# A change to a kernel

A Trainium2 kernel in raw Bass. Each change is traced through the code before it is run; then its result is given, and at the end why.

## The inputs

From the reference program:

~~~python
D_MODEL = 1024
BATCH = 1
SEQ = 512
DEPTH = 2
DEC_BATCH = 1
DEC_SEQ = 32
PAST_LEN = 512
CHUNK = 64
Q_BLOCK = 128
N_EVEN = (DEPTH + 1) // 2
N_ODD = DEPTH // 2
A_WIDTH = D_MODEL // 2
A_QK_DIM = 64
A_V_DIM = 2 * A_QK_DIM
A_HEADS = A_WIDTH // A_V_DIM
B_WIDTH = D_MODEL // 2
B_DK = 128
B_HEADS = B_WIDTH // B_DK
B_DV = B_WIDTH // B_HEADS
C_WIDTH = D_MODEL
C_DK = 128
C_DV = 128
C_HEADS = C_WIDTH // C_DK
CONV_W = 4
D_FF = 2816
EVEN_PROJ = 3 * A_WIDTH + 4 * B_WIDTH
ODD_PROJ = 4 * C_WIDTH + 2 * C_HEADS
NORM_EPS = 1e-6
DIFF_NORM_EPS = 1e-5
kernel_name = 'hybrid_streaming_encoder_step'
~~~

The reference program's inputs, by name, type and shape:

~~~text
x_prompt: float32 [1, 512, 1024]
x_sample: float32 [1, 32, 1024]
cache_attn_k: float32 [1, 1, 512, 4, 2, 64]
cache_attn_v: float32 [1, 1, 512, 4, 128]
state_hgrn: float32 [1, 1, 4, 128, 128]
state_delta: float32 [1, 1, 8, 128, 128]
cache_conv: float32 [1, 1, 3, 3072]
ffn1_norm: float32 [2, 1024]
ffn1_w_in: float32 [2, 1024, 5632]
ffn1_w_out: float32 [2, 2816, 1024]
mix_norm: float32 [2, 1024]
ffn2_norm: float32 [2, 1024]
ffn2_w_in: float32 [2, 1024, 5632]
ffn2_w_out: float32 [2, 2816, 1024]
even_w_in: float32 [1, 1024, 3584]
diff_lambda: float32 [1, 4, 64]
diff_norm: float32 [1, 128]
hgrn_lb_logits: float32 [2, 512]
hgrn_norm: float32 [1, 128]
even_w_out: float32 [1, 1024, 1024]
odd_w_in: float32 [1, 1024, 4112]
conv_w: float32 [1, 4, 3072]
delta_A_log: float32 [1, 8]
delta_dt_bias: float32 [1, 8]
delta_norm: float32 [1, 128]
odd_w_out: float32 [1, 1024, 1024]
final_norm: float32 [1024]
~~~

## The kernel

This version passes the check below. Parts that the changes do not touch are left out, as marked.

~~~python
import math
from contextlib import ExitStack
import numpy as np
import concourse.bass as bass
from concourse import mybir
F32 = mybir.dt.float32
F32R = mybir.dt.float32r
I32 = mybir.dt.int32
ACT = mybir.ActivationFunctionType
ALU = mybir.AluOpType
AX_X = mybir.AxisListType.X
ds = bass.ds
P = 128
D = 1024
KT = D // P
SEQ = 512
DEC = 32
T = SEQ + DEC
TOKENS = (slice(0, 288), slice(288, T))
PCOLS = (slice(224, 512), slice(0, T - 288))
# ... lines 21 to 34 left out
HEADS = 4
# ... lines 36 to 47 left out
        self.sem = ctx.enter_context(nc.semaphore(name))
        self.credit = credit
    def at(self, count):
        value = count + self.credit
        return max(value, 0) if isinstance(value, int) else value
# ... lines 53 to 56 left out
        self.sem, self.credit = sem, credit
# ... lines 58 to 94 left out
class Overlay:
    def __init__(self, nc, start, end):
        self.nc, self.at, self.end = nc, start, end
    def buf(self, name, shape, dt=F32):
        size = 4 * int(np.prod(shape[1:]))
        where = self.at
        self.at += (size + 31) // 32 * 32
        assert self.at <= self.end, f"{name}: {self.at - self.end} bytes too many"
        return self.nc.alloc_sbuf_tensor_at(name, shape, dt, offset=where)
# ... lines 104 to 106 left out
def build(nc, ctx, io):
    def sb(name, shape, dt=F32):
        return ctx.enter_context(nc.sbuf_tensor(name, shape, dt))
# ... lines 110 to 117 left out
    x = sb("x", [P, KT, T])
    raw = [sb(f"raw{s}", [P, KT, UW]) for s in range(2)]
    wh = [sb("wh0", [P, KT, UW], F32R)]
    wl = [sb("wl0", [P, KT, UW], F32R)]
    rstd = sb("rstd", [P, T])
    sq = [sb(f"sq{s}", [P, T]) for s in range(2)]
    ident = sb("ident", [P, P])
    ones = sb("ones", [P, P])
    COLS = 7 * KT + 7 * 24 + 8 + 3
    cols = sb("cols", [P, COLS])
# ... lines 128 to 134 stand in the diff
    conv_col = lambda ch, r: cols[:, ds(7 * KT + ch * 7 + r, 1)]
    LB = 7 * KT + 7 * 24
    G3 = LB + 8
    def rows_split(dve, row, done):
# ... lines 139 to 145 stand in the diff
    def two(ap):
        return ap.rearrange("p (a b) -> p a b", a=2)
    top = nc.sbuf_usable_end
    base = Overlay(nc, (nc.sbuf_base + 31) // 32 * 32, top)
    sample_at = Overlay(nc, base.at, top)
# ... lines 151 to 157 stand in the diff
    xl = base.buf("xl", [P, KT, T], F32R)
    norm_end = base.at
    arena = Overlay(nc, base.at, top)
    load = Overlay(nc, arena.at, top)
# ... lines 162 to 170 left out
    ffn = Overlay(nc, arena.at, top)
    hh = ffn.buf("hh", [P, KT, T], F32R)
    hl = ffn.buf("hl", [P, KT, T], F32R)
    bop_at = Overlay(nc, ffn.at, top)
# ... lines 175 to 178 left out
    wsum_at = [Overlay(nc, arena.at + half_tiles, top), Overlay(nc, arena.at + 3 * half_tiles, top)]
    wsum_first = [w.buf(f"wsum_first{i}", [P, 4, KH, P]) for i, w in enumerate(wsum_at)]
    sum_at = Overlay(nc, norm_at.at, norm_end)
    wsum = [sum_at.buf(f"wsum{i}", [P, 4, KH, P]) for i in range(2)]
    comb_at = Overlay(nc, norm_at.at + KT * T * 4, norm_end)
    m1c, m5c, u2c, u3c = ([comb_at.buf(f"{name}{i}", [P, TH]) for i in range(2)] for name in ("m1c", "m5c", "u2c", "u3c"))
    mixer = Overlay(nc, arena.at, top)
    mixh = mixer.buf("mixh", [P, KT, T], F32R)
    mixl = mixer.buf("mixl", [P, KT, T], F32R)
    av = Overlay(nc, arena.at, mixer.at)
# ... lines 189 to 202 left out
    smax = [av.buf(f"smax{s}", [P, 8]) for s in range(2)]
    hv = Overlay(nc, mixer.at, top)
    att = hv.buf("att", [P, 12, T])
# ... lines 206 to 217 stand in the diff
    hq = [chain_at[a].buf(f"hq{a}", [P, HEADS, DEC if a == NB else BLK]) for a in range(NB + 1)]
    htot = [chain_at[a].buf(f"htot{a}", [P, HEADS * (DEC if a == NB else BLK)]) for a in range(NB + 1)]
    hs = [chain_at[a].buf(f"hs{a}", [P, HEADS, BLK]) for a in range(NB + 1)]
# ... lines 221 to 224 left out
    hsum = hw2.buf("hsum", [P, NB + 1, HEADS])
    hroot = hw2.buf("hroot", [P, NB + 1, HEADS])
    dv = Overlay(nc, mixer.at, top)
# ... lines 228 to 234 stand in the diff
    gcol = dv.buf("gcol", [P, NB + 1, 8])
    ngamc = dv.buf("ngamc", [P, NB + 1, 8])
    betac = dv.buf("betac", [P, NB + 1, 8])
    nexpa = dv.buf("nexpa", [P, 8])
    sgate = dv.buf("sgate", [P, 2])
    sngam = dv.buf("sngam", [P, 2])
    shead = dv.buf("shead", [P, HEADS])
    dv_in = Overlay(nc, dv.at, top)
    pre = [dv_in.buf(f"pre{s}", [P, PADT]) for s in range(2)]
    cacc = [dv_in.buf(f"cacc{s}", [P, PADT - 3]) for s in range(2)]
    dv_blk = Overlay(nc, dv.at, top)
    dm = Overlay(nc, arena.at + KT * T * 4, mixer.at)
# ... lines 247 to 249 left out
    gate_at = Overlay(nc, arena.at, top)
    dgate = gate_at.buf("dgate", [P, KT, T])
    side = Overlay(nc, dm.at, mixer.at)
    l2q = [side.buf(f"l2q{s}", [P, T], F32R) for s in range(4)]
    low_at = Overlay(nc, arena.at, arena.at + KT * T * 4)
# ... lines 255 to 264 stand in the diff
    egam = both(dw_, "egam")
    dW = both(dw_, "dW")
    dBT = both(dw_, "dBT")
# ... lines 268 to 285 left out
    odd_lo = Overlay(nc, mixer.at, top)
    dlo = odd_lo.buf("dlo", [P, KT, T], F32R)
    kcoef = [dw_.buf(f"kcoef{g}", [P, HEADS]) for g in range(2)]
    final = Overlay(nc, arena.at, top)
    yout = [final.buf(f"yout{s}", [P, D]) for s in range(5)]
    final_n = Overlay(nc, norm_at.at, norm_end)
# ... lines 292 to 357 left out
    an_rms = sig("an_rms")
# ... lines 359 to 365 left out
    hg_prep = sig("hg_prep")
# ... lines 367 to 394 left out
    ab_gain = sig("ab_gain")
    ab_psum = sig("ab_psum")
    ab_row = sig("ab_row")
# ... lines 398 to 475 left out
        def __init__(self, f, at, kind, pair, s=0, part=0):
# ... lines 477 to 540 left out
    def split_lo(dve, u, slot, kt=KT):
        dve.wait_ge(hi_done.sem, hi_done.at(u + 1))
        nc.vector.tensor_tensor(wl[slot][:, 0:kt, :], raw[slot][:, 0:kt, :], wh[slot][:, 0:kt, :].bitcast(F32),
                                ALU.subtract).then_inc(lo_done.sem, 1)
# ... lines 545 to 559 left out
    def feed_act(act, n, m, par, products=True):
        act.wait_ge(x_ready.sem, x_ready.at(8 * n + m + 1))
        set_apart(act)
        if products:
            nc.scalar.activation(tile(xh, m), tile(x, m), ACT.Copy, scale=gain_of(n, m)).then_inc(xh_ready.sem, 1)
        act.wait_ge(ssq_done.sem, ssq_done.at(8 * n + m - 1))
        set_apart(act)
        nc.scalar.activation(sq[par][:], tile(x, m), ACT.Square).then_inc(sq_ready.sem, 1)
    def feed_dve(dve, n, m):
        dve.wait_ge(xh_ready.sem, xh_ready.at(8 * n + m + 1))
        nc.vector.scalar_tensor_tensor(out=tile(xl, m), in0=tile(x, m), scalar=gain_of(n, m),
                                       in1=tile(xh, m).bitcast(F32), op0=ALU.mult,
                                       op1=ALU.subtract).then_inc(xl_ready.sem, 1)
    def feed_pool(pool, n):
        for m in range(KT):
            pool.wait_ge(sq_ready.sem, sq_ready.at(8 * n + m + 1))
            set_apart(pool)
            if m == 0:
                nc.gpsimd.tensor_copy(ssq[:], sq[0][:]).then_inc(ssq_done.sem, 1)
            else:
                pool.wait_ge(ssq_done.sem, ssq_done.at(8 * n + m))
                set_apart(pool)
                nc.gpsimd.tensor_tensor(ssq[:], ssq[:], sq[m % 2][:], ALU.add).then_inc(ssq_done.sem, 1)
# ... lines 583 to 590 left out
    def stats_act(act, n):
        act.wait_ge(ssq_psum.sem, ssq_psum.at(n + 1))
        nc.scalar.activation(two(ssq[:]), halves(3), ACT.Sqrt, scale=1.0 / D, bias=eps[:, 0:1]).then_inc(rms_ready.sem, 1)
    def stats_dve(dve, n):
        dve.wait_ge(rms_ready.sem, rms_ready.at(n + 1))
        nc.vector.reciprocal(rstd[:], ssq[:]).then_inc(rstd_ready.sem, 1)
# ... lines 597 to 636 left out
    def op_split_lo(dve, u, i):
# ... lines 638 to 640 left out
        nc.vector.tensor_tensor(lo[:, 0:nk, :], op_source(u, i), hi[:, 0:nk, :].bitcast(F32), ALU.subtract).then_inc(op_lo.sem, 1)
# ... lines 642 to 787 left out
    def hidden_hi(act, u, c, done):
        act.wait_ge(h_made.sem, h_made.at(2 * FJ * u.f + 2 * u.pair + done))
        nc.scalar.activation(hh[:, (2 * u.pair + c) % KT, :], sq[c][:], ACT.Copy).then_inc(hh_ready.sem, 1)
    def hidden_lo(dve, u, c, done):
        m = (2 * u.pair + c) % KT
        dve.wait_ge(hh_ready.sem, hh_ready.at(2 * FJ * u.f + 2 * u.pair + done))
        nc.vector.tensor_tensor(hl[:, m, :], sq[c][:], hh[:, m, :].bitcast(F32), ALU.subtract).then_inc(hl_ready.sem, 1)
# ... lines 795 to 802 left out
    def bop_split_lo(dve, f, i):
# ... lines 804 to 806 left out
        nc.vector.tensor_tensor(bop[:, o, :, :], bopf[:, o, :, :], bop[:, 7 + o, :, :].bitcast(F32),
                                ALU.subtract).then_inc(bop_lo.sem, 1)
    def bop_normed(dve, f, n, k):
        first = 6 if k < KH else 4
        nc.vector.scalar_tensor_tensor(out=bopf[:, first:first + 2, k % KH, :], in0=two(x[:, k, :]), scalar=gain(n, k),
                                       in1=two(rstd[:]), op0=ALU.mult, op1=ALU.mult).then_inc(bop_norm.sem, 1)
# ... lines 813 to 847 left out
    def ffn_lead_pool(pool, f, n):
        pool.wait_ge(rstd_ready.sem, rstd_ready.at(n + 1))
        def gate(j, c):
            pool.wait_ge(gate_silu.sem, gate_silu.at(2 * LEAD_PAIRS * f + 2 * j + c + 1))
            nc.gpsimd.tensor_tensor(gbuf[c][:], gbuf[c][:], rstd[:], ALU.mult).then_inc(gate_rstd.sem, 1)
# ... lines 853 to 856 left out
    def weight_sum_dve(dve, u, k):
# ... lines 858 to 863 left out
        elif k == 1:
            dve.wait_ge(sum_made.sem, sum_made.at(4 * s + 1))
            nc.vector.tensor_tensor(out[:, 1, :, :], out[:, 0, :, :], block_raw(u, 0, 0), ALU.subtract).then_inc(sum_made.sem, 1)
        elif k == 2:
            dve.wait_ge(sum_made.sem, sum_made.at(4 * s + 2))
            nc.vector.tensor_tensor(out[:, 2, :, :], block_raw(u, 0, 1), out[:, 1, :, :], ALU.subtract).then_inc(sum_made.sem, 1)
        else:
            nc.vector.tensor_tensor(out[:, 3, :, :], block_raw(u, 0, 0), block_raw(u, 1, 0), ALU.subtract).then_inc(sum_made.sem, 1)
    def lead_product(dve, u, c):
# ... lines 873 to 876 left out
        nc.vector.tensor_tensor(two(sq[c][:]), halves(2 + c), two(gbuf[c][:]), ALU.mult).then_inc(h_made.sem, 1)
    def ffn_lead_dve(dve, f, n):
        g0, units, c0 = 2 * LEAD_PAIRS * f, ffns[f], U_FFN[f]
        def gate(j, c):
# ... lines 881 to 887 left out
            nc.vector.tensor_tensor(two(gbuf[c][:]), halves(c), two(rstd[:]), ALU.mult).then_inc(gate_scaled.sem, 1)
        def token_sum(out, a, b, done, needs):
            dve.wait_ge(bop_norm.sem, bop_norm.at(8 * f + done))
            if needs:
                dve.wait_ge(bop_sum.sem, bop_sum.at(4 * f + needs))
            nc.vector.tensor_tensor(bopf[:, out, :, :], bopf[:, a, :, :], bopf[:, b, :, :], ALU.subtract).then_inc(bop_sum.sem, 1)
# ... lines 894 to 1007 left out
    def tail_dve(dve, u):
        if u.kind == "seven" and u.s == 1:
            dve.wait_ge(op_used.sem, op_used.at(u.op + 7))
            dve.wait_ge(block_silu.sem, block_silu.at(3 * (u.seven // 2) + 1))
            nc.vector.tensor_tensor(sq[1][:, 0:TH], ps[:, 1, 0:TH], gbuf[1][:, 0:TH], ALU.mult).then_inc(h_made.sem, 1)
# ... lines 1013 to 1021 left out
    def ffn_seven_dve(dve, u):
        before, pair, outs, side = ffns[u.f][u.at - 1], u.seven // 2, outs_before[u.seven], u.seven % 2
# ... lines 1024 to 1052 left out
        if u.s == 1:
            dve.wait_ge(block_silu.sem, block_silu.at(3 * pair + 3))
            dve.wait_ge(block_out.sem, block_out.at(outs + 2))
            nc.vector.tensor_tensor(sq[1][:, TH:T], sq[1][:, TH:T], gbuf[1][:, TH:T], ALU.mult).then_inc(block_out.sem, 1)
# ... lines 1057 to 1059 left out
        if u.s == 1:
            dve.wait_ge(block_out.sem, block_out.at(outs + 4))
            nc.vector.tensor_tensor(sq[0][:], sq[0][:], gbuf[0][:], ALU.mult).then_inc(h_made.sem, 1)
    def ffn_mid_dve(dve, u):
        before, v = ffns[u.f][u.at - 1], ffns[u.f][u.at + 1]
# ... lines 1065 to 1089 left out
        before = ffns[f][u.at - 1]
# ... lines 1091 to 1177 left out
    def out_dve(dve, u0, o, parts, n, scale, end, split_made=False):
        final = end
        def pair(jj, q, end):
# ... lines 1181 to 1184 left out
            for c in range(2):
# ... lines 1186 to 1190 left out
                nc.vector.scalar_tensor_tensor(out=two(tile(x, m)), in0=halves(2 * q + c), scalar=scale,
                                               in1=two(tile(x, m)), op0=ALU.mult, op1=ALU.add).then_inc(x_ready.sem, 1)
# ... lines 1193 to 1265 left out
    def att_act_steps(act, h):
# ... lines 1267 to 1270 left out
        def exps(b):
# ... lines 1272 to 1276 left out
            for m in range(2):
                ins = nc.scalar.activation(sc[b % 2][:, m, 0:width(b)], sc[b % 2][:, m, 0:width(b)], ACT.Exp, scale=0.125,
                                           bias=smax[b % 2][:, 2 + m:3 + m], accum_out=smax[b % 2][:, 4 + m:5 + m])
# ... lines 1280 to 1288 left out
        def first():
# ... lines 1290 to 1293 left out
            nc.scalar.activation(qdec[64:P, DEC:2 * DEC], att[64:P, h, SEQ:T], ACT.Copy).then_inc(qd_ready.sem, 1)
# ... lines 1295 to 1309 left out
        def second():
# ... lines 1311 to 1315 left out
            nc.scalar.activation(att[:, h, 0:SEQ], ps[:, 7, :], ACT.Copy).then_inc(o_copied.sem, 1)
            copy_pt(4)
            act.wait_ge(tr_psum.sem, tr_psum.at(TR * h + TR))
            nc.scalar.activation(att[:, h, SEQ:T], ps[:, 6, 0:DEC], ACT.Copy).then_inc(tr_copied.sem, 1)
            act.wait_ge(tr_copied.sem, tr_copied.at(TR * h + TR))
            act.wait_ge(o_copied.sem, o_copied.at(h + 1))
            nc.scalar.activation(att[:, 4 + h, :], att[:, h, :], ACT.Square).then_inc(an_sq.sem, 1)
# ... lines 1323 to 1394 left out
    def att_pe_steps(pe, h):
# ... lines 1396 to 1409 left out
        def sample_kv():
            bank6(2)
            nc.tensor.transpose(ps[0:DEC, 6, 0:P], ks[:, SEQ:T], ident[:])
            nc.tensor.transpose(ps[0:DEC, 6, P:2 * P], vs[:, SEQ:T], ident[:]).then_inc(tr_psum.sem, 1)
# ... lines 1414 to 1419 left out
        def scores(b):
# ... lines 1421 to 1427 left out
            for m in range(2):
                ins = nc.tensor.matmul(ps[:, 4 + m, 0:width(b)], att[64 * m:64 * m + 64, h, b * P:(b + 1) * P],
                                       att[64 * m:64 * m + 64, 4 + h, 0:width(b)], start=True, stop=True)
            ins.then_inc(sc_psum.sem, 1)
        def transpose_p(b):
            pe.wait_ge(p_ready.sem, p_ready.at(5 * h + b + 1))
            bank6(4 + b)
            if b == NB:
                for kb in range(NB):
                    nc.tensor.transpose(ps[:, 6, kb * 2 * DEC:(kb + 1) * 2 * DEC], scd[:, kb * P:(kb + 1) * P], ident[0:64, 0:64])
                nc.tensor.transpose(ps[0:DEC, 6, NB * 2 * DEC:(NB + 1) * 2 * DEC], scd[:, PAST:PAST + DEC],
                                    ident[0:64, 0:64]).then_inc(tr_psum.sem, 1)
                return
            for kb in range(b + 1):
                ins = nc.tensor.transpose(ps[:, 6, kb * P:(kb + 1) * P], sc[b % 2][:, 0, kb * P:(kb + 1) * P], ident[:])
# ... lines 1443 to 1497 left out
        return step
    def even_proj_pe(pe, n):
# ... lines 1500 to 1509 stand in the diff
                pe.wait_ge(an_inv.sem, an_inv.at(3))
                pe.wait_ge(tr_copied.sem, tr_copied.at(TR * HEADS))
                pe.wait_ge(o_copied.sem, o_copied.at(HEADS))
# ... lines 1513 to 1519 stand in the diff
        for j in range(14):
            pe.wait_ge(lo_done.sem, lo_done.at(U_EVEN + j + 1))
# ... lines 1522 to 1544 left out
    def even_proj_act(act, n):
# ... lines 1546 to 1550 left out
        for j in range(14):
            split_hi(act, U_EVEN + j + 1, (j + 1) % 2)
            if j == 0:
                stats_act(act, n)
            if FIRST <= j < FIRST + 2 * HEADS:
# ... lines 1556 to 1562 stand in the diff
                nc.scalar.activation(hlb[:, 4:8], hlb[:, 0:4], ACT.Sigmoid).then_inc(hg_gate.sem, 1)
                act.wait_ge(proj_out.sem, proj_out.at(pos(19) + 1))
                nc.scalar.activation(hb[:, 4:8, :], hb[:, 4:8, :], ACT.Sigmoid).then_inc(hg_gate.sem, 1)
            if j == FIRST + 9:
                for h in range(HEADS):
                    act.wait_ge(an_mul.sem, an_mul.at(h + 1))
                    nc.scalar.activation(mixh[:, h, :], att[:, 8 + h, :], ACT.Copy, scale=lamv[:, 6:7]).then_inc(an_hi.sem, 1)
# ... lines 1570 to 1574 left out
    def even_proj_dve(dve, n):
        def evac(tp):
            even_tile_done(dve, tp)
            nc.vector.tensor_tensor(two(even_dst(tp)), halves(tp % 2), two(rstd[:]), ALU.mult).then_inc(proj_out.sem, 1)
        def norm_mul(h):
            dve.wait_ge(an_wide.sem, an_wide.at(h + 1))
            nc.vector.tensor_tensor(two(att[:, 8 + h, :]), halves(3 - h % 2), two(att[:, h, :]), ALU.mult).then_inc(an_mul.sem, 1)
        def norm_lo(h):
            dve.wait_ge(an_hi.sem, an_hi.at(h + 1))
            nc.vector.scalar_tensor_tensor(out=mixl[:, h, :], in0=att[:, 8 + h, :], scalar=lamv[:, 6:7],
                                           in1=mixh[:, h, :].bitcast(F32), op0=ALU.mult, op1=ALU.subtract).then_inc(att_mixed.sem, 1)
        nc.vector.memset(asel[:], 0.0).then_inc(hg_prep.sem, 1)
# ... lines 1587 to 1593 stand in the diff
                stats_dve(dve, n)
                dve.wait_ge(rstd_ready.sem, rstd_ready.at(n + 1))
                nc.vector.memset(row_parts[:].bitcast(F32), 0.0)
# ... lines 1597 to 1606 left out
        dve.wait_ge(an_rms.sem, an_rms.at(1))
        nc.vector.reciprocal(an_row, an_row).then_inc(an_inv.sem, 1)
        dve.wait_ge(an_inv.sem, an_inv.at(1))
        rows_split(dve, an_row, an_inv)
# ... lines 1611 to 1627 left out
        nc.vector.tensor_scalar(hlb[:, 8:12], hlb[:, 4:8], -1.0, 1.0, ALU.mult, ALU.add).then_inc(hg_prep.sem, 1)
        dve.wait_ge(hg_prep.sem, hg_prep.at(3))
        for h in range(HEADS):
            nc.vector.tensor_scalar(hb[:, 4 + h, :], hb[:, 4 + h, :], hlb[:, 8 + h:9 + h], hlb[:, 4 + h:5 + h],
                                    ALU.mult, ALU.add).then_inc(hg_prep.sem, 1)
        evac(2 * j)
        for h in range(HEADS):
            dve.wait_ge(hg_prep.sem, hg_prep.at(4 + h))
            nc.vector.tensor_scalar(kbuf[:, h, :], hb[:, 4 + h, :], -1.0, 1.0, ALU.mult, ALU.add).then_inc(hg_prep.sem, 1)
# ... lines 1637 to 1643 left out
    class HChain:
# ... lines 1645 to 1664 left out
        def halves(self, buf, half):
            return buf.rearrange("p h (x two f) -> p h x two f", two=2, f=half)
# ... lines 1667 to 1672 left out
    def hgrn_pool(pool):
        pool.wait_ge(hg_prep.sem, hg_prep.at(3 + 2 * HEADS))
# ... lines 1675 to 1687 left out
    def hgrn_act(act):
# ... lines 1689 to 1700 left out
        def root(hg):
            act.wait_ge(hg_sum.sem, hg_sum.at(hg.turn))
            nc.scalar.activation(hroot[0:hg.n, hg.a, :], hsum[0:hg.n, hg.a, :], ACT.Sqrt, scale=1.0 / P,
                                 bias=eps[0:hg.n, 0:1]).then_inc(hg_root.sem, 1)
        def high(hg):
            act.wait_ge(hg_og.sem, hg_og.at(hg.turn))
            nc.scalar.activation(hg.tokens(mixh, 4), hq[hg.a][:], ACT.Copy, scale=HGAIN).then_inc(hg_hi.sem, 1)
# ... lines 1708 to 1725 left out
    def hgrn_dve(dve):
# ... lines 1727 to 1731 left out
        for hg in hchains:
            dve.wait_ge(hg_dg.sem, hg_dg.at(hg.a + 1))
            nc.vector.tensor_tensor(hs[hg.a][0:hg.n, :, 0:hg.n], hg.bank(hg.a, hg.n),
                                    ident[0:hg.n, 0:hg.n].unsqueeze(1).broadcast_to([hg.n, HEADS, hg.n]), ALU.mult).then_inc(hg_s0.sem, 1)
        for l, hg in hgrn_levels():
# ... lines 1737 to 1742 left out
            if n == BLK:
                out = hs[hg.a][0:n].rearrange("p h (x two f) -> p (h x) two f", two=2, f=half)[:, :, 1, :]
                nc.vector.copy_predicated(out, mask.rearrange("p h (x f) -> p (h x) f", f=half),
                                          scores.rearrange("p h (x two f) -> p (h x) two f", two=2, f=half)[:, :, 1, :]).then_inc(hg_s.sem, 1)
# ... lines 1747 to 1760 left out
        def state(k, hg, old, new, bank):
            if old is not None:
# ... lines 1763 to 1766 left out
                nc.vector.tensor_tensor(new[:], old[:], hg.total(hg.levels).broadcast_to([P, HEADS, P]), ALU.mult).then_inc(hg_half.sem, 1)
# ... lines 1768 to 1776 left out
        def scale(hg):
# ... lines 1778 to 1785 left out
        def low(hg):
            dve.wait_ge(hg_hi.sem, hg_hi.at(hg.turn))
            nc.vector.scalar_tensor_tensor(out=hg.tokens(mixl, 4), in0=hq[hg.a][:], scalar=HGAIN,
                                           in1=hg.tokens(mixh, 4).bitcast(F32), op0=ALU.mult, op1=ALU.subtract).then_inc(hg_lo.sem, 1)
# ... lines 1790 to 1817 left out
    def hgrn_pe(pe):
        pe.wait_ge(proj_out.sem, proj_out.at(28))
        pe.wait_ge(an_mul.sem, an_mul.at(HEADS))
        pe.wait_ge(hg_prep.sem, hg_prep.at(3 + 2 * HEADS))
# ... lines 1822 to 1880 left out
    def hgrn_between(pe, c, done):
        if done:
# ... lines 1883 to 1885 left out
    def hgrn_turns(pe, c):
        for a in H_ORDER[0:2] if c == 0 else H_ORDER[2:]:
# ... lines 1888 to 1892 left out
            for h in range(HEADS):
                ins = nc.tensor.transpose(hg.bank(turn_bank(hg), hg.n, P)[:, h, :], hg.rows()[:, h, :], ident[0:hg.n, 0:hg.n])
# ... lines 1895 to 1897 left out
    TOK0 = [b * P for b in range(NB)] + [T - P]
# ... lines 1899 to 1901 left out
    def side_banks(p):
        return 3 - p % 2
    def odd_proj_pe(pe, n):
# ... lines 1905 to 1914 left out
        def sums(v):
            for i in (2 * v, 2 * v + 1):
# ... lines 1917 to 1919 left out
                for b in range(2):
                    for a, part in enumerate((l2q, l2l)):
                        ins = nc.tensor.matmul(ps[0:16, 6 + b, PCOLS[b]], sel_r[:, i, :], part[i % 4][:, TOKENS[b]],
                                               start=i == 0 and a == 0, stop=i == 15 and a == 1)
            ins.then_inc(l2_psum.sem, 1)
        def widen(p):
# ... lines 1926 to 1931 left out
                pe.wait_ge(l2_done.sem, l2_done.at(p - 1))
            if p in (4, 8, 12):
# ... lines 1934 to 1940 stand in the diff
            pe.wait_ge(l2_done.sem, l2_done.at(4 * r + 3))
            pe.wait_ge(tap0.sem, tap0.at(8 * r + 8))
            for e in range(8):
                ins = nc.tensor.transpose(ps[0:6, 6 + e // 4, (e % 4) * P:(e % 4 + 1) * P], dtail[:, 8 * r + e, :], ident[:])
            ins.then_inc(tail_psum.sem, 1)
        for v in range(16):
            s = v % 2
            pe.wait_ge(lo_done.sem, lo_done.at(U_ODD + v + 1))
            for c in range(2):
# ... lines 1950 to 1960 left out
                if i == 0:
                    stats_pe(pe, n)
# ... lines 1963 to 1979 stand in the diff
            if v == 10:
                pe.wait_ge(l2_rt.sem, l2_rt.at(1))
# ... lines 1982 to 1986 left out
    def gates_act(act):
        act.dma_start(wab[:], io["odd_w_in"][0, :, 4 * D:4 * D + 16].rearrange("(k p) n -> p k n", p=P)).then_inc(ab_loaded.sem, 16)
# ... lines 1989 to 2002 left out
    def gates_dve_gain(dve, n):
        dve.wait_ge(ab_loaded.sem, ab_loaded.at(32))
        nc.vector.memset(gate_n[:], 0.0)
        nc.vector.memset(gcol[:], 0.0)
        nc.vector.memset(sel[:], 0.0).then_inc(ab_gain.sem, 1)
# ... lines 2008 to 2019 stand in the diff
        nc.vector.tensor_copy(gate_n[0:DEC, NB, :], ps[P - DEC:P, 6, 16 * NB:16 * GB]).then_inc(gt.sem, 1)
        dve.wait_ge(gt.sem, gt.at(1))
        nc.vector.tensor_tensor(gz[:, :, :, 0], gate_n[:, :, 0:8], adt[:, 8:16].unsqueeze(1).broadcast_to([P, GB, 8]), ALU.add).then_inc(gt.sem, 1)
# ... lines 2023 to 2027 left out
    def gates_dve_decay(dve):
# ... lines 2029 to 2033 left out
        nc.vector.reciprocal(gz[:, :, :, 3], gz[:, :, :, 5]).then_inc(gt.sem, 1)
        dve.wait_ge(gt.sem, gt.at(6))
# ... lines 2036 to 2042 stand in the diff
        dve.wait_ge(gta.sem, gta.at(3))
        nc.vector.tensor_scalar(betac[:], betac[:], 1.0e-37, None, ALU.max).then_inc(gt.sem, 1)
    def gates_dve_gam(dve):
        dve.wait_ge(gam_sum.sem, gam_sum.at(1))
        dve.wait_ge(gta.sem, gta.at(4))
        nc.vector.tensor_tensor(ngamc[:], betac[:], ps[:, 6, 0:8 * GB].rearrange("p (b h) -> p b h", b=GB), ALU.subtract).then_inc(gt.sem, 1)
    def conv_dve(dve, n):
# ... lines 2050 to 2054 left out
        def conv_tile(i):
# ... lines 2056 to 2059 left out
            nc.vector.tensor_tensor(pre[c][:, 3:3 + SEQ], flat[:, PAT:PAT + SEQ], rstd[:, 0:SEQ], ALU.mult)
            nc.vector.tensor_copy(pre[c][:, 3 + SEQ:6 + SEQ], cols[:, 7 * KT + 4 + 7 * i:7 * KT + 7 + 7 * i])
            nc.vector.tensor_tensor(pre[c][:, 6 + SEQ:PADT], flat[:, PAT + SEQ:PAT + T], rstd[:, SEQ:T], ALU.mult).then_inc(proj_out.sem, 1)
# ... lines 2063 to 2073 left out
        def unit_norm(p):
            i = L2_ORDER[p]
            dve.wait_ge(l2_wide.sem, l2_wide.at(p + 1))
            nc.vector.scalar_tensor_tensor(out=two(db[:, i, :]), in0=halves(side_banks(p)), scalar=P ** -0.5 if i < 8 else 1.0,
                                           in1=two(db[:, i, :]), op0=ALU.mult, op1=ALU.mult).then_inc(l2_done.sem, 1)
        def gate_tile(i):
            tile_ready(i)
            nc.vector.tensor_tensor(two(dgate[:, i - 24, :]), halves(odd_banks(i)), two(rstd[:]), ALU.mult).then_inc(proj_out.sem, 1)
        nc.vector.memset(pre[0][:, 0:3], 0.0)
        nc.vector.memset(pre[1][:, 0:3], 0.0)
        for v in range(16):
# ... lines 2085 to 2087 left out
            if v == 0:
# ... lines 2089 to 2091 left out
                nc.vector.memset(row_parts[:].bitcast(F32), 0.0)
# ... lines 2093 to 2116 left out
    def conv_act(act, n):
# ... lines 2118 to 2125 left out
        def first_tap(i):
            act.wait_ge(proj_out.sem, proj_out.at(I_ODD + i + 1))
            nc.scalar.activation(cacc[i % 2][:], pre[i % 2][:, 0:PADT - 3], ACT.Copy,
                                 scale=cols[:, 7 * KT + 7 * i:7 * KT + 7 * i + 1]).then_inc(tap0.sem, 1)
# ... lines 2130 to 2138 left out
        for v in range(16):
# ... lines 2140 to 2156 left out
            if v == 10:
                act.wait_ge(l2_psum.sem, l2_psum.at(8))
                nc.scalar.activation(two(l2r), halves(3, 16), ACT.Sqrt, scale=1.0, bias=eps[0:16, 0:1]).then_inc(l2_rt.sem, 1)
# ... lines 2160 to 2202 left out
    def onorm_root(act, dp):
        act.wait_ge(dl_oss.sem, dl_oss.at(dp.e(1)))
        nc.scalar.activation(ort[0:dp.n, dp.b, :], oss[0:dp.n, dp.b, :], ACT.Sqrt, scale=1.0 / P,
                             bias=eps[0:dp.n, 0:1]).then_inc(dl_ort.sem, 1)
    def onorm_hi(act, dp, g):
        act.wait_ge(dl_og.sem, dl_og.at(dp.e(g)))
        nc.scalar.activation(dp.heads(mixh, g), gst[g][:, :, 0:dp.n], ACT.Copy, scale=ODD_GAIN).then_inc(dl_hi.sem, 1)
# ... lines 2210 to 2222 left out
    def onorm_lo(dve, dp, g):
        dve.wait_ge(dl_hi.sem, dl_hi.at(dp.e(g)))
        nc.vector.scalar_tensor_tensor(out=dp.heads(dlo, g), in0=gst[g][:, :, 0:dp.n], scalar=ODD_GAIN,
                                       in1=dp.heads(mixh, g).bitcast(F32), op0=ALU.mult, op1=ALU.subtract).then_inc(dl_lo.sem, 1)
# ... lines 2227 to 2340 left out
    def sample_act(act, step):
# ... lines 2342 to 2374 left out
        if step == "root":
            after_act(act, "ssc")
            nc.scalar.activation(sSq[:], sSq[:], ACT.Sqrt, scale=1.0 / P, bias=eps[:, 0:1]).then_inc(sm_act.sem, 1)
        if step == "hi":
            after_dve(act, "og")
            nc.scalar.activation(mixh[:, :, SEQ:T], by_head(sO), ACT.Copy, scale=ODD_GAIN).then_inc(sm_act.sem, 1)
# ... lines 2381 to 2390 left out
    def sample_dve(dve, step):
        def level_mask(l):
            return dlev[:, l:l + 1, :].broadcast_to([P, 2, P])
        def pad(g):
            nc.vector.tensor_tensor(sPad[:], sV[:, g, :].unsqueeze(1).broadcast_to([P, HEADS, P]),
                                    shead[:].unsqueeze(2).broadcast_to([P, HEADS, P]), ALU.mult).then_inc(sm_dve.sem, 1)
# ... lines 2397 to 2410 left out
        if step == "kk":
# ... lines 2412 to 2418 left out
            nc.vector.tensor_tensor(sU[:], eye, sBl[:], ALU.subtract).then_inc(sm_dve.sem, 1)
        if step == "b0":
            after_psum(dve, "b0")
            nc.vector.tensor_tensor(sX[:], eye, sbank(0, 0), ALU.subtract).then_inc(sm_dve.sem, 1)
# ... lines 2423 to 2425 left out
        if step in ("x1", "x2", "x3", "x4"):
            l = int(step[1])
            after_psum(dve, step)
            nc.vector.tensor_tensor(sX[:], sX[:], sbank(1, 0), ALU.subtract).then_inc(sm_dve.sem, 1)
# ... lines 2430 to 2432 left out
        if step == "ks":
            after_psum(dve, "ks")
            nc.vector.tensor_tensor(by_head(sRt), sample_tokens(2), sbank(1, 0).rearrange("p g (h t) -> p (g h) t", h=HEADS),
                                    ALU.subtract).then_inc(sm_dve.sem, 1)
# ... lines 2437 to 2454 left out
        if step == "lo":
            after_act(dve, "hi")
            nc.vector.scalar_tensor_tensor(out=dlo[:, :, SEQ:T], in0=by_head(sO), scalar=ODD_GAIN, in1=mixh[:, :, SEQ:T].bitcast(F32),
                                           op0=ALU.mult, op1=ALU.subtract).then_inc(sm_dve.sem, 1)
# ... lines 2459 to 2521 left out
    def delta_pool(pool, dl):
        n = dl.n
        def mask(l, g):
# ... lines 2525 to 2533 left out
            nc.gpsimd.tensor_tensor(dBl[l % 2][g][0:n, :, 0:n], dBT[g][0:n, :, 0:n],
                                    dlev[0:n, l:l + 1, 0:n].broadcast_to([n, HEADS, n]), ALU.mult).then_inc(dl_mask.sem, 1)
        eye = ident[0:n, 0:n].unsqueeze(1).broadcast_to([n, HEADS, n])
        for g in GROUPS:
# ... lines 2538 to 2540 left out
            nc.gpsimd.tensor_tensor(dU[g][0:n, :, 0:n], eye, dBl[1][g][0:n, :, 0:n], ALU.subtract).then_inc(dl_u0.sem, 1)
# ... lines 2542 to 2552 left out
    def delta_dve(dve, dl, dp):
# ... lines 2554 to 2564 left out
        def level0(g):
# ... lines 2566 to 2568 left out
            nc.vector.tensor_tensor(dBl[1][g][0:n, :, 0:n], dBT[g][0:n, :, 0:n],
                                    dlev[0:n, 0:1, 0:n].broadcast_to([n, HEADS, n]), ALU.mult).then_inc(dl_b0.sem, 1)
        def first_x(g):
            dve.wait_ge(dl_z.sem, dl_z.at(dl.lev(0, g)))
            nc.vector.tensor_tensor(dX[g][0:n, :, 0:n], eye, bank(g, 0, n, n), ALU.subtract).then_inc(dl_xu.sem, 1)
# ... lines 2574 to 2579 left out
        scale, gates, los = 2, (3, 4), (5, 6)
        for g in GROUPS:
            dve.wait_ge(dl_z.sem, dl_z.at(dl.lev(1, g)))
            nc.vector.tensor_tensor(dZ[g][0:n, :, 0:n], bank(g, 0, n, n),
                                    dlev[0:n, 1:2, 0:n].broadcast_to([n, HEADS, n]), ALU.mult).then_inc(dl_zm.sem, 1)
        for l in range(1, dl.levels):
            if l == dl.levels - 1:
                for g in GROUPS:
# ... lines 2588 to 2590 left out
                    nc.vector.tensor_tensor(dr[g][0:n], dvn[g][0:n], bank(g, 3, P, n), ALU.subtract).then_inc(dl_r.sem, 1)
            sample_dve(dve, sample_step(dl.b, l, "a"))
            for g in GROUPS:
# ... lines 2594 to 2599 left out
                nc.vector.tensor_tensor(dX[g][0:n, :, 0:n], dX[g][0:n, :, 0:n], bank(g, 0, n, n), ALU.subtract).then_inc(dl_xu.sem, 1)
# ... lines 2601 to 2617 left out
        for g in GROUPS:
            dve.wait_ge(dl_vp.sem, dl_vp.at(dl.e(g)))
            dve.wait_ge(dl_zc.sem, dl_zc.at(dl.lem(dl.levels - 1, g)))
            nc.vector.tensor_tensor(dvv[g][0:n], dZ[g][0:n], bank(g, 0, P, n), ALU.subtract).then_inc(dl_v.sem, 1)
# ... lines 2622 to 2775 left out
    def odd_pool(pool):
        for i in range(16):
# ... lines 2778 to 2784 left out
            nc.gpsimd.tensor_tensor(l2l[i % 4][:], l2x[i % 2][:], l2q[i % 4][:].bitcast(F32), ALU.subtract).then_inc(l2_lo.sem, 1)
# ... lines 2786 to 2797 left out
        nc.gpsimd.tensor_tensor(wl[1][:], raw[1][:], wh[1][:].bitcast(F32), ALU.subtract).then_inc(lo_done.sem, 1)
# ... lines 2799 to 2805 left out
    def odd_out_first(pe):
        last, u0, n = DBlock(NB - 1), U_ODD + 16, 5
        def tile_half(q, c, b):
            for k in range(KT):
                w_hi, w_lo = wh[q][:, k, c * P:(c + 1) * P], wl[q][:, k, c * P:(c + 1) * P]
                for a, (w, r) in enumerate(((w_hi, mixh), (w_hi, dlo), (w_lo, mixh))):
                    ins = nc.tensor.matmul(ps[:, 2 * (2 * q + c) + b, PCOLS[b]], w, r[:, k, TOKENS[b]],
# ... lines 2813 to 2834 left out
    def load_pe(pe, high):
# ... lines 2836 to 2838 left out
        for m in range(KT):
            if m == 2:
                pe.wait_ge(vec_loaded.sem, vec_loaded.at(16 * VECS))
                for g in range(KT):
                    ins = nc.tensor.transpose(ps[:, 2, 7 * g:7 * g + 7], rows_gain[:, g * P:(g + 1) * P], ident[0:7, 0:7])
# ... lines 2844 to 2851 left out
            for b in range(NB):
                nc.tensor.transpose(ps[:, 2 * s, b * P:(b + 1) * P], xnat[:, b, m * P:(m + 1) * P], ident[:])
            nc.tensor.transpose(ps[:, 2 * s + 1, 0:DEC], xnat_dec[:, m * P:(m + 1) * P],
                                ident[0:DEC, 0:DEC]).then_inc(xt_done.sem, 1)
            for k in {5: (0,), 6: (1, 2), 7: (3, 4, 5, 6, 7)}.get(m, ()):
                high(k)
    def late_pe(pe):
# ... lines 2859 to 2862 left out
        for m in range(24):
            nc.tensor.transpose(ps[:, 6, 7 * (KT + m):7 * (KT + m) + 7], rows_conv[:, m * P:(m + 1) * P], ident[0:7, 0:7])
        for m in range(4):
            nc.tensor.transpose(ps[:, 6, LB + 2 * m:LB + 2 * m + 2], rows_lb[:, m * P:(m + 1) * P], ident[0:2, 0:2])
        nc.tensor.transpose(ps[:, 6, G3:G3 + 3], rows_g3[:], ident[0:3, 0:3]).then_inc(cols_psum.sem, 1)
        nc.tensor.matmul(ps[:, 7, 0:272], ones[0:1, :], row_lam[:], start=True, stop=True).then_inc(lam_psum.sem, 1)
    def load_dve(dve):
# ... lines 2870 to 2872 left out
            nc.vector.tensor_copy(x[:, m, :], ps[:, 2 * s:2 * s + 2, :].rearrange("p a n -> p (a n)")[:, 0:T]).then_inc(x_ready.sem, 1)
        turned(0)
# ... lines 2875 to 2882 stand in the diff
            feed_dve(dve, 0, m - 2)
        feed_dve(dve, 0, KT - 2)
# ... lines 2885 to 2890 stand in the diff
        nc.vector.tensor_copy(adt[:], ps[:, 7, 256:272])
        nc.vector.tensor_copy(lam_all[:], ps[:, 7, 0:256]).then_inc(lam_step.sem, 1)
# ... lines 2893 to 2897 left out
    def lam_dve(dve):
        dve.wait_ge(lam_exp.sem, lam_exp.at(1))
        dve.wait_ge(cols_ready.sem, cols_ready.at(2))
        nc.vector.tensor_scalar(lamv[:, 4:5], lamv[:, 3:4], lamv[:, 2:3], -LAM_INIT, ALU.subtract, ALU.add).then_inc(lam_step.sem, 1)
# ... lines 2902 to 2908 left out
    def output_pe(pe, n):
        def rows(b, r):
            for m in range(KT):
                ins = nc.tensor.transpose(ps[0:r, 2 * (b % 3) + m // 4, (m % 4) * P:(m % 4 + 1) * P],
                                          yt[:, m, b * P:b * P + r], ident[:])
# ... lines 2914 to 2934 left out
    def output_act(act, n):
        act.wait_ge(ssq_psum.sem, ssq_psum.at(n + 1))
        nc.scalar.activation(ycol[:, 0:NB], ps[:, 6, 0:NB], ACT.Sqrt, scale=1.0 / D, bias=eps[:, 0:1])
        nc.scalar.activation(ycol[0:DEC, NB:NB + 1], ps[0:DEC, 6, NB:NB + 1], ACT.Sqrt, scale=1.0 / D,
                             bias=eps[0:DEC, 0:1]).then_inc(rms_ready.sem, 1)
        act.wait_ge(rstd_ready.sem, rstd_ready.at(n + 1))
        for i, (b, r) in enumerate(YB[0::2]):
            act.wait_ge(y_psum.sem, y_psum.at(b + 1))
            nc.scalar.activation(yout[b][0:r, :].rearrange("p (a n) -> p a n", a=2), y_banks(b, r), ACT.Copy,
                                 scale=ycol[0:r, b:b + 1]).then_inc(y_act.sem, 1)
# ... lines 2945 to 2975 left out
    def _(act):
        for s in (hi_done, tap0):
            s.credit_by(act)
        act.dma_start(ident[:], io["c_ident"]).then_inc(in_loaded.sem, 16)
# ... lines 2980 to 3066 left out
~~~

## The check

Each version is built for the chip and then run in the instruction-level simulator with its race detector on. The run must end, and the outputs must be finite and agree with the reference within bounds. A version can fail by a data race, a semaphore race, a deadlock, NaN or inf, wrong values, a read of memory that it has not written, or a refusal by the build. The simulator fills memory that was never written with NaN and refuses most reads of bytes that still belong to an earlier tile. The race detector takes semaphore waits and drains, with what follows from them, as order. Queue order serves between TensorE's matmuls and transposes, except in the row-tile case below; on another engine it does not order a compute instruction's write after an earlier compute instruction's read, whatever the distance. It also counts as data races, when nothing orders them, two engines on one PSUM bank and 32-partition quadrant, reads included; two matmuls from different row tiles of one tiling mode into one bank and quadrant; and two Pool instructions in which different Q7 cores both read or both write the same 16 partitions, the cores being counted from each operand's start partition. A wait on an engine's compute instruction covers its earlier compute instructions. Most reads of SBUF or PSUM bytes last written under another tensor's name are refused, padding included.

## Change 1, to the kernel above

~~~diff
--- before.py
+++ after.py
@@ -128,7 +128,8 @@
     eps = sb("eps", [P, 2])
     adt = sb("adt", [P, 16])
     lamv = sb("lamv", [P, 8])
-    pick = sb("pick", [48, 16], F32R)
+    pick = sb("pick", [P, 16], F32R)
+    apick = sb("apick", [P, 4], F32R)
     ps = ctx.enter_context(nc.psum_tensor("ps", [P, 8, 512], F32))
     gain = lambda n, m: cols[:, m * 7 + n:m * 7 + n + 1]
     gain_at = lambda n, m: cols[:, ds(m * 7 + n, 1)]
@@ -139,7 +140,7 @@
         r = row.shape[0]
         nc.vector.tensor_copy(row_parts[0:r, :], row).then_inc(done.sem, 1)
         dve.wait_ge(done.sem, done.at(2))
-        nc.vector.tensor_tensor(row_parts[32:32 + r, :], row, row_parts[0:r, :].bitcast(F32), ALU.subtract).then_inc(done.sem, 1)
+        nc.vector.tensor_tensor(row_parts[64:64 + r, :], row, row_parts[0:r, :].bitcast(F32), ALU.subtract).then_inc(done.sem, 1)
     def halves(slot, rows=P):
         flat = ps[0:rows, 2 * slot:2 * slot + 2, :].rearrange("p a n -> p (a n)")
         return two(flat[:, PAT:PAT + T])
@@ -151,7 +152,7 @@
     wh.append(base.buf("wh1", [P, KT, UW], F32R))
     wl.append(base.buf("wl1", [P, KT, UW], F32R))
     sample_at.end = base.at
-    row_parts = Overlay(nc, base.at, top).buf("row_parts", [48, T], F32R)
+    row_parts = Overlay(nc, base.at, top).buf("row_parts", [P, T], F32R)
     ssq = base.buf("ssq", [P, T])
     norm_at = Overlay(nc, base.at, top)
     xh = base.buf("xh", [P, KT, T], F32R)
@@ -206,12 +207,12 @@
     hb = hv.buf("hb", [P, 16, T])
     hstate = [hv.buf(f"hstate{s}", [P, HEADS, P]) for s in range(2)]
     hlb = hv.buf("hlb", [P, 12])
-    asel = hv.buf("asel", [P, 4, 4])
+    asel = hv.buf("asel", [P, 4, 32])
     kbuf_at = Overlay(nc, arena.at + 4 * T * 4, mixer.at)
     kbuf = kbuf_at.buf("kbuf", [P, HEADS, T])
     hmask_at = Overlay(nc, arena.at + (KT + 4) * T * 4, mixer.at)
     hmask = hmask_at.buf("hmask", [P, LEVELS * HEADS * 64], I32)
-    an_row = sq[0][0:4, :]
+    an_row = sq[0][0:64, :]
     hw = Overlay(nc, norm_at.at, norm_end)
     hw2 = Overlay(nc, mixer.at, mixer.at + 12 * T * 4)
     chain_at = [hw, hw, hw, hw2, hw2]
@@ -228,7 +229,7 @@
     db = dv.buf("db", [P, 24, T])
     dtail = dv.buf("dtail", [P, 24, 6])
     wab = dv.buf("wab", [P, KT, 16])
-    wabg = dv.buf("wabg", [P, KT, 16])
+    gsum = dv.buf("gsum", [P, 16])
     sel = dv.buf("sel", [P, 16, 16])
     gate_n = dv.buf("gate_n", [P, NB + 1, 16])
     gz = dv.buf("gz", [P, NB + 1, 8, 6])
@@ -255,10 +256,11 @@
     l2l = [low_at.buf(f"l2l{s}", [P, T], F32R) for s in range(4)]
     l2x = [low_at.buf(f"l2x{s}", [P, T]) for s in range(2)]
     sel_r = low_at.buf("sel_r", [P, 16, 16], F32R)
+    wabg = low_at.buf("wabg", [P, KT, 32])
     tails = Overlay(nc, dm.at, mixer.at)
     trow = [tails.buf(f"trow{s}", [6, D]) for s in range(3)]
     l2r = sq[0][0:16, :]
-    gate_row = sq[1][0:16, :]
+    gate_row = sq[1][:]
     dw_ = Overlay(nc, norm_at.at, norm_end)
     both = lambda where, name: [where.buf(f"{name}{g}", [P, HEADS, BLK]) for g in range(2)]
     gst = both(dw_, "gst")
@@ -1500,10 +1502,12 @@
         def norm_sums():
             pe.wait_ge(an_sq.sem, an_sq.at(HEADS))
             pe.wait_ge(biased.sem, biased.at(10 * HEADS))
-            for h in range(HEADS):
+            for a in range(0, HEADS, 2):
                 for b in range(2):
-                    ins = nc.tensor.matmul(ps[0:4, 4 + b, PCOLS[b]], asel[:, h, :], att[:, 4 + h, TOKENS[b]],
-                                           start=h == 0, stop=h == HEADS - 1)
+                    for h in (a, a + 1):
+                        at = 32 * (h % 2)
+                        ins = nc.tensor.matmul(ps[at:at + 32, 4 + b, PCOLS[b]], asel[:, h, :], att[:, 4 + h, TOKENS[b]],
+                                               start=a == 0, stop=a == HEADS - 2)
             ins.then_inc(an_psum.sem, 1)
         def norm_wide(h):
             if h == 0:
@@ -1513,7 +1517,7 @@
             elif h > 1:
                 pe.wait_ge(an_mul.sem, an_mul.at(h - 1))
             for b in range(2):
-                ins = nc.tensor.matmul(ps[:, 2 * (3 - h % 2) + b, PCOLS[b]], pick[:, h:h + 1].broadcast_to([48, P]),
+                ins = nc.tensor.matmul(ps[:, 2 * (3 - h % 2) + b, PCOLS[b]], apick[:, h:h + 1].broadcast_to([P, P]),
                                        row_parts[:, TOKENS[b]], start=True, stop=True)
             ins.then_inc(an_wide.sem, 1)
         steps = [att_pe_steps(pe, h) for h in range(HEADS)]
@@ -1556,7 +1560,7 @@
                 steps[(j - FIRST) // 2][(j - FIRST) % 2]()
             if j == FIRST + 8:
                 act.wait_ge(an_psum.sem, an_psum.at(1))
-                nc.scalar.activation(two(an_row), halves(2, 4), ACT.Sqrt, scale=1.0 / P, bias=eps[0:4, 1:2]).then_inc(an_rms.sem, 1)
+                nc.scalar.activation(two(an_row), halves(2, 64), ACT.Sqrt, scale=1.0 / P, bias=eps[0:64, 1:2]).then_inc(an_rms.sem, 1)
                 attention_over(act)
                 act.dma_start(hmask[:], io["c_hmask"]).then_inc(hg_tables.sem, 16)
                 act.wait_ge(hg_prep.sem, hg_prep.at(1))
@@ -1587,7 +1591,7 @@
         lbr = cols[:, LB:LB + 8].rearrange("p (m r) -> p m r", r=2)
         nc.vector.tensor_tensor(hlb[:, 0:4], lbr[:, :, 0], lbr[:, :, 1], ALU.subtract)
         dve.wait_ge(hg_prep.sem, hg_prep.at(1))
-        nc.vector.memset(asel[:].rearrange("p a b -> p (a b)")[:, 0:16:5], 1.0).then_inc(hg_prep.sem, 1)
+        nc.vector.memset(asel[:].rearrange("p a b -> p (a b)")[:, 0:128:33], 1.0).then_inc(hg_prep.sem, 1)
         for j in range(FIRST):
             split_lo(dve, U_EVEN + j + 1, (j + 1) % 2)
             if j == 0:
@@ -1934,7 +1938,7 @@
                 pe.wait_ge(tail_copied.sem, tail_copied.at(p // 4))
             i = L2_ORDER[p]
             for b in range(2):
-                ins = nc.tensor.matmul(ps[:, 2 * side_banks(p) + b, PCOLS[b]], pick[:, i:i + 1].broadcast_to([48, P]),
+                ins = nc.tensor.matmul(ps[:, 2 * side_banks(p) + b, PCOLS[b]], pick[:, i:i + 1].broadcast_to([P, P]),
                                        row_parts[:, TOKENS[b]], start=True, stop=True)
             ins.then_inc(l2_wide.sem, 1)
         def tail_round(r):
@@ -1963,17 +1967,18 @@
                 if i >= 24:
                     widen(2 * (i - 24) + 1)
             if v == 0:
-                pe.wait_ge(ab_gain.sem, ab_gain.at(3))
+                pe.wait_ge(ab_gain.sem, ab_gain.at(4))
                 pe.wait_ge(rms_ready.sem, rms_ready.at(n + 1))
                 for b in range(2):
                     for k in range(KT):
-                        ins = nc.tensor.matmul(ps[0:16, 6 + b, PCOLS[b]], wabg[:, k, :], x[:, k, TOKENS[b]],
-                                               start=k == 0, stop=k == KT - 1)
+                        at = 32 * (k % 4)
+                        ins = nc.tensor.matmul(ps[at:at + 32, 6 + b, PCOLS[b]], wabg[:, k, :], x[:, k, TOKENS[b]],
+                                               start=k < 4, stop=k >= 4)
                 ins.then_inc(ab_psum.sem, 1)
             if v == 1:
                 pe.wait_ge(ab_row.sem, ab_row.at(1))
                 for b in range(GB):
-                    ins = nc.tensor.transpose(ps[:, 6, 16 * b:16 * b + 16], gate_row[:, TOK0[b]:TOK0[b] + P], ident[0:16, 0:16])
+                    ins = nc.tensor.matmul(ps[:, 6, 16 * b:16 * b + 16], gate_row[:, TOK0[b]:TOK0[b] + P], gsum[:], start=True, stop=True)
                 ins.then_inc(ab_col.sem, 1)
             if 2 <= v <= 9:
                 sums(v - 2)
@@ -2008,12 +2013,16 @@
         gains = cols[:, 0:7 * KT].rearrange("p (k n) -> p k n", n=7)[:, :, n:n + 1]
         dve.wait_ge(ab_gain.sem, ab_gain.at(1))
         nc.vector.memset(sel[:].rearrange("p a b -> p (a b)")[:, 0:256:17], 1.0).then_inc(ab_gain.sem, 1)
-        nc.vector.tensor_tensor(wabg[:], wab[:], gains.broadcast_to([P, KT, 16]), ALU.mult).then_inc(ab_gain.sem, 1)
-        dve.wait_ge(ab_gain.sem, ab_gain.at(2))
+        nc.vector.memset(wabg[:], 0.0)
+        for at in range(0, P, 32):
+            ins = nc.vector.tensor_copy(gsum[at:at + 32, :], ident[at:at + 32, at:at + 16])
+        ins.then_inc(ab_gain.sem, 1)
+        dve.wait_ge(ab_gain.sem, ab_gain.at(3))
+        nc.vector.tensor_tensor(wabg[:, :, 0:16], wab[:], gains.broadcast_to([P, KT, 16]), ALU.mult).then_inc(ab_gain.sem, 1)
         nc.vector.tensor_copy(sel_r[:], sel[:])
     def gates_dve_row(dve):
         dve.wait_ge(ab_psum.sem, ab_psum.at(1))
-        nc.vector.tensor_tensor(two(gate_row), halves(3, 16), two(rstd[0:16, :]), ALU.mult).then_inc(ab_row.sem, 1)
+        nc.vector.tensor_tensor(two(gate_row), halves(3), two(rstd[:]), ALU.mult).then_inc(ab_row.sem, 1)
     def gates_dve_col(dve):
         dve.wait_ge(ab_col.sem, ab_col.at(1))
         nc.vector.tensor_copy(gate_n[:, 0:NB, :], ps[:, 6, 0:16 * NB].rearrange("p (b e) -> p b e", b=NB))
@@ -2036,7 +2045,7 @@
         nc.vector.tensor_tensor(gz[:, :, :, 4], gz[:, :, :, 1], gz[:, :, :, 3], ALU.mult).then_inc(gt.sem, 1)
         dve.wait_ge(gt.sem, gt.at(7))
         nc.vector.scalar_tensor_tensor(out=gz[:, :, :, 2], in0=gz[:, :, :, 0], scalar=0.0, in1=gz[:, :, :, 4], op0=ALU.max, op1=ALU.add).then_inc(ab_gain.sem, 1)
-        dve.wait_ge(ab_gain.sem, ab_gain.at(4))
+        dve.wait_ge(ab_gain.sem, ab_gain.at(5))
         for b, n in [(b, P) for b in range(NB)] + [(NB, DEC)]:
             ins = nc.vector.scalar_tensor_tensor(out=gcol[0:n, b, :], in0=gz[0:n, b, :, 2], scalar=-1.0, in1=nexpa[0:n, :], op0=ALU.mult, op1=ALU.mult)
         ins.then_inc(gt.sem, 1)
@@ -2875,8 +2884,6 @@
         turned(1)
         dve.wait_ge(cols_psum.sem, cols_psum.at(1))
         nc.vector.tensor_copy(cols[:, 0:7 * KT], ps[:, 2, 0:7 * KT]).then_inc(cols_ready.sem, 1)
-        nc.vector.tensor_copy(pick[0:32, :], ident[0:32, 0:16])
-        nc.vector.tensor_copy(pick[32:48, :], ident[32:48, 32:48])
         dve.wait_ge(cols_ready.sem, cols_ready.at(1))
         for m in range(2, KT):
             turned(m)
@@ -2885,6 +2892,13 @@
         feed_dve(dve, 0, KT - 1)
         split_lo(dve, 0, 0)
     def late_dve(dve):
+        nc.vector.memset(pick[:].bitcast(F32), 0.0)
+        nc.vector.memset(apick[:].bitcast(F32), 0.0)
+        for at in (0, 64):
+            nc.vector.tensor_copy(pick[at:at + 32, :], ident[at:at + 32, at:at + 16])
+        for at in range(0, P, 32):
+            odd = at // 32 % 2
+            nc.vector.tensor_copy(apick[at:at + 32, odd:4:2], ident[at:at + 32, at + odd:at + 4:2])
         dve.wait_ge(cols_psum.sem, cols_psum.at(2))
         nc.vector.tensor_copy(cols[:, 7 * KT:COLS], ps[:, 6, 7 * KT:COLS]).then_inc(cols_ready.sem, 1)
         dve.wait_ge(lam_psum.sem, lam_psum.at(1))
~~~

### Trace

1. Hunks in order.
   - `pick` goes from 48 to 128 partitions, and `apick` is new.
   - `rows_split` puts low parts at partition 64, and `row_parts` has 128 rows.
   - `asel` is [P,4,32] and `an_row` has 64 rows.
   - `wabg` moves to `low_at` with 32 columns. `gsum` takes its old place, and `gate_row` is all of `sq[1]`.
   - `norm_sums` uses quadrants 0 and 1 of banks 4 and 5.
   - `norm_wide` reads `apick`, and `widen` contracts over 128 rows.
   - The Sqrt covers 64 rows, and the `asel` diagonal step is 33.
   - The gate matmuls fill four quadrants of banks 6 and 7, and the transposes become matmuls with `gsum`.
   - `ab_gain` counts shift by one.
   - The `pick` fill moves to `late_dve`, with memsets before the copies.

2. Space. `pick` keeps 64 bytes per partition; `apick` adds 16, perhaps 32 after rounding. In `hv`: att 26112, hb 34816, hstate 4096, hlb 64, asel 512, in all 65600 (65152 before). In `dv` before: db 52224, dtail 576, wab 512, wabg 512, sel 1024, gate_n 320, gz 960, three of 160, four of 32, then pre and cacc 4 × 2208, in all 65568. So the larger of these two ends grows by 32 bytes, about 64 with `apick`. Taking UW as 256, everything below the mixer end is near 147050, giving about 212650 against about 208 KiB. Lines 110 to 117 are left out, so the total cannot be closed exactly. The growth is small, and a refusal remains a slight possibility.

3. `low_at`: l2l 4 × 2176 = 8704, l2x 4352, sel_r 1024, wabg 1024, in all 15104 of 17408. It fits. `wabg` occupies 14080..15104 from `arena.at`, and `sel_r` 13056..14080. Both lie inside tile 6 of the earlier `hh` (13056..15232). Does the memset meet a late FFN reader? `sel_r` is written a few instructions later with only the engine's own `ab_gain` waits between, so its outside order matches the new memset's. `dgate` covers these bytes only from tile 24, long after v == 0.

4. `asel`: flat indices 0, 33, 66, 99 are [0,0], [1,1], [2,2], [3,3]. The diagonal write follows `hg_prep.at(1)`, which the full memset raises. In `norm_sums`, a=0 writes h=0 at quadrant 0 and h=1 at quadrant 1 with start; a=2 adds h=2 and h=3 with stop. Sums land on partitions 0, 2, 33 and 35, the rest being 0. Each quadrant has its own start, which by the Trainium skill's PSUM page clears only the written quadrants. K is 128 in all of them, so only column tiles differ. Order and values hold.

5. Sqrt reads `halves(2, 64)`, all written. Empty rows give sqrt(1e-5), with reciprocal about 316, finite. Whether `eps[:,1]` is filled beyond row 4 stands in left-out lines. `rows_split` with r=64 writes 0..63 and 64..127. Both inputs of the subtract start at partition 0, which is legal.

6. `apick`: at=0 gives column 0 → partition 0 and column 2 → 2. At=32, odd=1 gives column 1 → 33 and column 3 → 35. At=64 gives 64 and 66, and at=96 gives 97 and 99. These are the high and low parts of step 4. `pick`: i → partitions i and 64+i for i below 16, matching r=16. Rows 16..63 and 80..127 of `row_parts` are zero from the full memset. The selections are right.

7. `gates_dve_gain`: sel memset gives 1, diagonal 2, last gsum copy 3, wabg product 4. The DVE waits for 3 before the product, covering the wabg memset. PE waits for 4, and the gz write is 5, with its wait at 5. Columns 16..31 of `wabg` hold zeros. The counts agree.

8. Gate matmuls: k=0..3 start quadrants 0..3, k=4..7 add and stop, in bank 6 and then 7. `halves(3)` reads 128 written partitions. `gsum[at+r, r]` is 1 for r below 16 and 0 for the other rows, so the product sums four partials into [128 tokens, 16]. `gate_row` is fully written before `ab_row`, and TOK0[4] = 416 puts the last 32 tokens on partitions 96..127. PE overwrites bank 6 only after that wait. This part is sound.

9. `late_dve` remains. Its instructions are, in order: `memset(pick)`, `memset(apick)`, `tensor_copy(pick[0:32])`, `tensor_copy(pick[64:96])`, then four copies into `apick`. None of the memsets carries a `then_inc`, and the first wait is `cols_psum.at(2)`, after all the copies. Is the overlap of memset and copy ordered? The copy into `pick[0:32, :]` writes bytes that `memset(pick[:])` wrote, with one memset between. No semaphore or drain lies in that path. The detector takes waits and drains as order, and queue order is granted only to TensorE.

10. Does anything in the vector engine close it? The Trainium skill's VectorE page says the flush after each op is not a visibility fence, though one intervening op removed the measured stale read. That is a read after a write; for two writes it gives no fence. The page's held instructions do not cover the first pair either: memset and copy both start in quadrant 0. The same kernel orders such pairs elsewhere: the `asel` diagonal follows its memset with a `tensor_tensor` between and still has `dve.wait_ge(hg_prep.sem, hg_prep.at(1))`, and the `sel` and `wabg` rewrites have waits too. The old `pick` fill had two disjoint copies and needed none.

11. Later readers: `norm_wide` waits `an_inv.at(3)`, which covers the copies, so only the write-write pairs are open. `ident` was loaded before the transposes that `load_dve` waited on.

12. Weighing: arithmetic, counts and banks agree. The open place is step 9, present on every schedule and met early, before the projections. In-order landing could keep the values right, but the detector's rule as stated leaves the pair unordered. The forecast is a data race on `pick`, then `apick`; the main doubt is whether two same-engine writes one instruction apart are reported.

Verdict before the run: it fails with a data race (chance of passing: 40 in 100).

### Result

The version failed with a data race.

~~~text
RaceCondition: Single-core race (core 0)
WRITE(pick) without proper synchronization with prior op WRITE(pick) which is DVE instruction #29, but this WRITE is only synchronized with DVE instructions through #26.
Prior Instruction I-6113 : DVE Memset out=[dt.float32@pick_set:[[16, 128], [1, 16]]] mode=Const constant=0 
Current Instruction I-6115 : DVE TensorCopy out=[dt.float32r@pick_set:[[16, 32], [1, 16]]] in=[dt.float32@ident_set:[[128, 32], [1, 16]]] 
~~~

## Trying a fix

Step 9 found this: I-6113, DVE #29, is `memset(pick)`, and I-6115 is the copy into `pick[0:32]`, covered only through #26. `apick` has the same gap. Placing both memsets before the `cols_ready` increment lets the existing wait at 1 cover them without changing counts.

~~~diff
--- before.py
+++ after.py
@@ -2884,4 +2884,6 @@
         turned(1)
         dve.wait_ge(cols_psum.sem, cols_psum.at(1))
+        nc.vector.memset(pick[:].bitcast(F32), 0.0)
+        nc.vector.memset(apick[:].bitcast(F32), 0.0)
         nc.vector.tensor_copy(cols[:, 0:7 * KT], ps[:, 2, 0:7 * KT]).then_inc(cols_ready.sem, 1)
         dve.wait_ge(cols_ready.sem, cols_ready.at(1))
@@ -2893,6 +2895,4 @@
         split_lo(dve, 0, 0)
     def late_dve(dve):
-        nc.vector.memset(pick[:].bitcast(F32), 0.0)
-        nc.vector.memset(apick[:].bitcast(F32), 0.0)
         for at in (0, 64):
             nc.vector.tensor_copy(pick[at:at + 32, :], ident[at:at + 32, at:at + 16])
~~~

`load_dve` waits for `cols_ready.at(1)` right after the increment, and a wait on an engine's compute instruction covers its earlier compute instructions, so every later copy follows both memsets. No count, tile or space total changes. The copies write disjoint rows or quadrants. The doubt left is a second fault hidden by the first, perhaps in the gate matmuls, the `wabg` overlay or `eps` on its wider rows; those read as sound. Chance of passing: 83 in 100.

The patched version passed the check.

The run confirms that both memsets, placed ahead of the increment that `cols_ready.at(1)` waits for, are ordered before the copies left in `late_dve`. It is a cure and adds no wait and no count; it gives up nothing of the change. The run does not show whether the `apick` pairs would have been reported on their own, and the patched version was not run on a chip.

## Why change 1 failed

The rule comes from the check and the message: on VectorE, program order alone does not order two writes of the same bytes; a drain, or a wait that covers the first write, must stand between them. Before the change, `pick` was filled by two disjoint copies, so no pair needed order.

Harm on a chip is unclear. The VectorE page's measured stale case is a read after a write, and here both accesses are writes.

The trace in hindsight. Step 9 decided it. Step 3 is loose on one point: `dgate` begins at tile 24, but `wabg`'s bytes 14080..15104 lie in `dgate` index 6 (13056..15232), written at i = 30. Its conclusion stands. Step 2 assumes a UW of 256 and rests on left-out lines; its space doubt is settled, since the version was built and run. Step 5 left open whether `eps[:,1]` is filled beyond row 4; the patched version keeps that Sqrt and passes, so the values suffice in the simulator. Step 12's main doubt, whether two same-engine writes one instruction apart are reported, is settled by the message.

To carry over. When a vector fill of disjoint pieces becomes a whole-buffer memset followed by partial copies, look for a drain between the memset and the first overlapping copy, or for a wait there that covers the memset, directly, through a later instruction of the same engine or by way of another engine; an unrelated instruction between them does not count as order for this race detector.
